# A change to a kernel

A Trainium2 kernel in raw Bass. Each change is traced through the code before it is run; then its result is given, and at the end why.

## The inputs

From the reference program:

~~~python
D_MODEL = 2048
BATCH = 1
SEQ = 256
DEPTH = 2
N_MIXERS = 2
N_HEADS = 16
HEAD_DIM = D_MODEL // N_HEADS
ATTN_WIDTH = N_HEADS * HEAD_DIM
MOBA_BLOCK = 256
MOBA_TOPK = 3
Q_CHUNK = 8
ROPE_THETA = 10000.0
CONV_WIDTH = D_MODEL
CONV_K = 31
RMS_EPS = 1e-6
LN_EPS = 1e-5
NEG = -1e30
N_ATTN_LAYERS = (DEPTH + 1) // 2
N_CONV_LAYERS = DEPTH // 2
kernel_name = "hybrid_moba_conformer_sandwich"
_drawn_inputs = setup_inputs
def setup_inputs(seed: int = 0) -> dict:
    key = jax.random.key(seed)
    ks = jax.random.split(key, 16)
    f32 = jnp.float32
    nrm = lambda k, shape, scale: jax.random.normal(k, shape, f32) * scale
    return {
        "x": nrm(ks[0], (BATCH, SEQ, D_MODEL), 1.0),
        "pre_norm_g": 1.0 + nrm(ks[1], (DEPTH, D_MODEL), 0.05),
        "post_norm_g": 1.0 + nrm(ks[2], (DEPTH, D_MODEL), 0.05),
        "attn_w_in": nrm(ks[3], (N_ATTN_LAYERS, D_MODEL, 4 * ATTN_WIDTH), D_MODEL ** -0.5),
        "attn_w_out": nrm(ks[4], (N_ATTN_LAYERS, ATTN_WIDTH, D_MODEL), ATTN_WIDTH ** -0.5),
        "conv_w_in": nrm(ks[5], (N_CONV_LAYERS, D_MODEL, 3 * CONV_WIDTH), D_MODEL ** -0.5),
        "conv_b_in": nrm(ks[6], (N_CONV_LAYERS, 2 * CONV_WIDTH), 0.02),
        "conv_w_dw": nrm(ks[7], (N_CONV_LAYERS, CONV_K, CONV_WIDTH), CONV_K ** -0.5),
        "conv_b_dw": nrm(ks[8], (N_CONV_LAYERS, CONV_WIDTH), 0.02),
        "conv_ln_g": 1.0 + nrm(ks[9], (N_CONV_LAYERS, CONV_WIDTH), 0.05),
        "conv_ln_b": nrm(ks[10], (N_CONV_LAYERS, CONV_WIDTH), 0.02),
        "conv_w_out": nrm(ks[11], (N_CONV_LAYERS, CONV_WIDTH, D_MODEL), CONV_WIDTH ** -0.5),
        "conv_b_out": nrm(ks[12], (N_CONV_LAYERS, D_MODEL), 0.02),
    }
def setup_inputs(seed=0):
    import zlib
    import numpy as np
    out = dict(_drawn_inputs(seed))
    spreads = {}
    factors = {'conv_b_in': 4.332, 'conv_ln_b': 4.847}
    for name, (base, spread) in spreads.items():
        noise = np.random.default_rng([zlib.crc32(name.encode()), seed]).standard_normal(out[name].shape)
        drawn = base * np.exp(spread * noise) if base else spread * noise
        out[name] = __import__('jax').numpy.asarray(drawn.astype(out[name].dtype))
    for name, factor in factors.items():
        out[name] = (out[name] * factor).astype(out[name].dtype)
    return out
~~~

## The kernel

This version passes the check below. Parts that the changes do not touch are left out, as marked.

~~~python
import numpy as np
from contextlib import ExitStack
import concourse.bass as bass
from concourse import mybir
P = 128
SEQ = 256
D = 2048
MT = SEQ // P
KT = D // P
NCOL = 512
SL_K = 2
SLICES = KT // SL_K
RING = 4
LOADS = 4
G = 4
NG = D // NCOL
HALF = 64
TAPS = 31
PAD = TAPS - 1
UW = PAD + SEQ
SCALE = float(P) ** -0.5
RMS_EPS = 1e-6
LN_EPS = 1e-5
S_QKVZ = 0
S_OUT0 = S_QKVZ + 4 * NG * SLICES
S_AG = S_OUT0 + NG * SLICES
S_Z = S_AG + 2 * NG * SLICES
S_OUT1 = S_Z + NG * SLICES
V_PRE0, V_PRE1, V_BA, V_BG, V_BDW, V_LNG, V_LNB = range(0, 7 * KT, KT)
NPRE = 2 * KT
NVEC = 5 * KT
ROOT_AT = 27
FINAL_AT = (28, 30)
ROWS_AT = (7, 9, 11, 23)
LEAD = 2
SPLIT_AFTER = ((0,), (1,), (2,), (3,), (4, 5), (6,), (7, 8), (9,))
SQUARES_AFTER = (1, 2, 3, 5)
STAGED = 4
OUT_PARTS = ([slice(c, c + NCOL) for c in range(0, D, NCOL)],
             [slice(0, 768), slice(768, 1408), slice(1408, 1792), slice(1792, D)])
DW_ROWS = TAPS * KT // 4
def build(nc, x, pre_g, post_g, w_in0, w_out0, w_in1, b_in, w_dw, b_dw, ln_g, ln_b, w_out1, b_out,
          rope_cos, rope_sin, identity, causal, out):
    f32, f32r = mybir.dt.float32, mybir.dt.float32r
    ALU, ACT, AX = mybir.AluOpType, mybir.ActivationFunctionType, mybir.AxisListType
    ctx = ExitStack()
    with ctx:
        def sem(name):
            return ctx.enter_context(nc.semaphore(name))
        arena = ctx.enter_context(nc.sbuf_tensor("arena", [P, 207 * 256], f32))
        KB = 1024
        base = nc.sbuf_base - 207 * KB
        def at(name, offset, shape, dt=f32):
            size = 4
            for n in shape[1:]:
                size *= n
            if dt == mybir.dt.bfloat16:
                size //= 2
            assert offset + size <= 207 * KB, name
            return nc.alloc_sbuf_tensor_at(name, shape, dt, offset=base + offset)
        raw = at("raw", 0, [P, LOADS, 4, NCOL])
        w_hi = at("w_hi", 32 * KB, [P, RING, SL_K, NCOL], f32r)
        w_lo = at("w_lo", 48 * KB, [P, RING, SL_K, NCOL], f32r)
        xrow = at("xrow", 64 * KB, [P, MT, D])
        A = 80 * KB
        xT_hi = at("xT_hi", A, [P, KT, SEQ], f32r)
        xT_lo = at("xT_lo", A + 16 * KB, [P, KT, SEQ], f32r)
        gpost0 = at("gpost0", A, [P, D])
        B = 112 * KB
# ... lines 70 to 92 left out
        C = 176 * KB
# ... lines 94 to 103 left out
        vec = at("vec", C + 20 * KB, [P, NPRE + NVEC])
# ... lines 105 to 107 left out
        ident = at("ident", C + 24 * KB + 512, [P, P])
# ... lines 109 to 127 left out
        acc = ctx.enter_context(nc.psum_tensor("acc", [P, 2, MT, NCOL], f32))
        X = [ctx.enter_context(nc.psum_tensor(f"X{i}", [P, NCOL], f32)) for i in range(4)]
        raw_ready = [sem(f"raw_ready{i}") for i in range(LOADS)]
        hi_ready = [sem(f"hi_ready{i}") for i in range(RING)]
        lo_ready = [sem(f"lo_ready{i}") for i in range(RING)]
        w_used = [sem(f"w_used{i}") for i in range(RING)]
        first_hi = [sem(f"first_hi{i}") for i in range(RING)]
        first_lo = [sem(f"first_lo{i}") for i in range(RING)]
        first_used = [sem(f"first_used{i}") for i in range(RING)]
        rows_out = sem("rows_out")
        acc_read = sem("acc_read")
        half_in = [sem("half_in0"), sem("half_in1")]
        x0_in = sem("x0_in")
        x_in = [sem(f"x_in{i}") for i in range(NG)]
        ident_in = sem("ident_in")
        pre_in = sem("pre_in")
        vec_in = sem("vec_in")
        dw_in = sem("dw_in")
        rope_in = sem("rope_in")
        gpost0_in = sem("gpost0_in")
        bcast1_in = sem("bcast1_in")
        vec_T = sem("vec_T")
        vec_ready = sem("vec_ready")
        const_set = sem("const_set")
        xT_done = sem("xT_done")
        xhi_ready = sem("xhi_ready")
        xlo_ready = sem("xlo_ready")
# ... lines 155 to 199 left out
        def cols(w):
            return w.rearrange("(t p) n -> p t n", p=P)
        def rounds(first, it, per, s):
            in_loop = first == S_AG and not isinstance(it, int)
            shift = RING if in_loop or first + s >= S_AG + RING else 0
            return it * (per // RING) + (first + s - shift) // RING + 1
        def apart(first, it, s):
            return first == S_AG and isinstance(it, int) and it == 0 and s < RING
        def hi_of(first, it, s):
            return w_first[s][0][:] if apart(first, it, s) else w_hi[:, s % RING]
        def lo_of(first, it, s):
            return w_first[s][1][:] if apart(first, it, s) else w_lo[:, s % RING]
        def units(h, m):
            return SLICES + (RING * m + h + 1 if h < RING else RING + h + 1)
        def loaded(first, it, per, s):
            n = it * (per // 2 // LOADS) + (first + s) // 2 // LOADS + 1
            if first == S_AG:
                return 16 * n + 16 * (n - S_AG // 2 // LOADS)
            return 16 * n + (16 * ((S_Z - S_AG) // 2 // LOADS) if first > S_AG else 0)
        @block.sync
        def _(sp):
            def load(first, it, per, j, w, col):
                u = first // 2 + j
                slot = u % LOADS
                if first or not isinstance(it, int) or it or j >= LOADS:
                    for i in (0, 1):
                        sp.wait_ge(lo_ready[(2 * u + i) % RING],
                                   rounds(first - 2 * LOADS, it, per, 2 * j + i))
                kg = j % 4
                sp.dma_start(raw[:, slot], cols(w)[:, 4 * kg:4 * kg + 4, bass.ds(col, NCOL)]
                             ).then_inc(raw_ready[slot], 16)
            xv = x.rearrange("b (m p) n -> p (b m) n", p=P)
            c = slice(0, SEQ)
            sp.dma_start(xrow[:, :, c], xv[:, :, c]).then_inc(x0_in, 16)
            sp.dma_start(ident[:], identity).then_inc(ident_in, 16)
            wv = cols(w_in0[0])
            def half_load(n, half, done):
                k = 2 * SL_K * n + SL_K * half
                sp.dma_start(raw[:, n, half * SL_K:(half + 1) * SL_K], wv[:, k:k + SL_K, 0:NCOL]).then_inc(done, 16)
            half_load(0, 0, half_in[0])
            c = slice(SEQ, NCOL)
            sp.dma_start(xrow[:, :, c], xv[:, :, c]).then_inc(x_in[0], 16)
            half_load(0, 1, raw_ready[0])
            for n in range(1, NG):
                c = slice(n * NCOL, (n + 1) * NCOL)
                sp.dma_start(xrow[:, :, c], xv[:, :, c]).then_inc(x_in[n], 16)
                if n == 1:
                    half_load(1, 0, half_in[1])
                    half_load(1, 1, raw_ready[1])
                else:
                    load(S_QKVZ, 0, 32, n, w_in0[0], 0)
            for v, rows, src in ((V_BA, 2 * KT, b_in), (V_BDW, KT, b_dw), (V_LNG, KT, ln_g), (V_LNB, KT, ln_b)):
                sp.dma_start(vec_rows[v - NPRE:v - NPRE + rows, :], src.rearrange("l (t c) -> (l t) c", c=P)
                             ).then_inc(vec_in, 16)
            sp.dma_start(cos_t[:], rope_cos).then_inc(rope_in, 16)
            sp.dma_start(sin_t[:], rope_sin).then_inc(rope_in, 16)
            sp.dma_start(mask[:], causal).then_inc(rope_in, 16)
            sp.dma_start(dw_rows[:], w_dw[0].rearrange("k (t c) -> (k t) c", c=P)
                         .rearrange("(q r) c -> r q c", r=DW_ROWS)).then_inc(dw_in, 16)
            for j in range(4, 16):
                load(S_QKVZ, 0, 32, j, w_in0[0], (j // 4) * D)
            with sp.Fori(1, NG) as g:
                for j in range(16):
                    load(S_QKVZ, g, 32, j, w_in0[0], g * NCOL + (j // 4) * D)
            for j in range(16):
                load(S_OUT0, 0, 32, j, w_out0[0], (j // 4) * NCOL)
                if j == 3:
                    sp.wait_ge(w_used[RING - 1], rounds(S_OUT0, 0, 0, -1))
                    sp.dma_start(gpost0[:], post_g[0:1].to_broadcast([P, D])).then_inc(gpost0_in, 16)
            def pair_load(i, j):
                    u = S_AG // 2 + j
                    for r in (0, 1):
                        old = 2 * j + r - 2 * LOADS
                        if not isinstance(i, int):
                            sp.wait_ge(lo_ready[old % RING], rounds(S_AG, i, 16, old))
                        elif 0 <= old < RING:
                            sp.wait_ge(first_lo[old], 1)
                        else:
                            sp.wait_ge(lo_ready[old % RING], rounds(S_AG - 2 * LOADS, 0, 16, 2 * j + r))
                    kg = j % 4
                    for e in (0, 1):
                        sp.dma_start(raw[:, u % LOADS, :, e * SEQ:(e + 1) * SEQ],
                                     cols(w_in1[0])[:, 4 * kg:4 * kg + 4,
                                                    bass.ds(i * NCOL + (j // 4) * SEQ + e * D, SEQ)]
                                     ).then_inc(raw_ready[u % LOADS], 16)
            for j in range(8):
                pair_load(0, j)
# ... lines 287 to 292 left out
            for j in range(16):
                load(S_OUT1, 0, 32, j, w_out1[0], (j // 4) * NCOL)
                if j == 5:
                    sp.wait_ge(fT_done, NG)
                    sp.dma_start(gpost1[:], post_g[1:2].to_broadcast([P, D])).then_inc(bcast1_in, 16)
                    sp.dma_start(bout[:], b_out[0:1].to_broadcast([P, D])).then_inc(bcast1_in, 16)
            ov = out.rearrange("b (m p) n -> p (b m) n", p=P)
            n = 0
            for m in range(MT):
                for c in OUT_PARTS[m]:
                    n += 1
                    sp.wait_ge(o_ready, n)
                    sp.dma_start(ov[:, m, c], xrow[:, m, c]).then_inc(stored, 16)
            sp.wait_ge(stored, 16 * n)
        @block.tensor
        def _(pe):
            def row_products(first, s, m, hi, lo):
                par = ((first + s) // SLICES) % 2
                a, rows = acc[:, par, m], slice(m * P, (m + 1) * P)
                wh, wl = hi_of(first, 0, s), lo_of(first, 0, s)
                for i in range(SL_K):
                    k = SL_K * (s % SLICES) + i
                    nc.tensor.matmul(a, hi[:, k, rows], wh[:, i], start=(k == 0), stop=False)
                    nc.tensor.matmul(a, hi[:, k, rows], wl[:, i], start=False, stop=False)
                    last = nc.tensor.matmul(a, lo[:, k, rows], wh[:, i], start=False, stop=(k == KT - 1))
                return last
            def slice_products(first, it, per, s, hi, lo):
                slot = s % RING
                par = ((first + s) // SLICES) % 2
                pe.wait_ge(lo_ready[slot], rounds(first, it, per, s))
                order = [(i, m) for i in range(SL_K) for m in range(MT)]
                for n, (i, m) in enumerate(order):
# ... lines 325 to 329 left out
                    last = nc.tensor.matmul(a, lo[:, k, rows], w_hi[:, slot, i], start=False,
                                            stop=(k == KT - 1))
                last.then_inc(w_used[slot], 1)
            def pair_T(rows, bank, tile):
                for i in range(2):
                    for m in range(MT):
                        last = nc.tensor.transpose(bank[:, i * SEQ + m * P:i * SEQ + (m + 1) * P],
                                                   rows[:, m, (tile + i) * P:(tile + i + 1) * P], ident[:])
                return last
            def row_T(h, m):
                pe.wait_ge(x1_ready[m], h + 1)
                for i in range(2):
                    last = nc.tensor.transpose(X[h % 4][:, i * SEQ + m * P:i * SEQ + (m + 1) * P],
                                               xrow[:, m, (2 * h + i) * P:(2 * h + i + 1) * P], ident[:])
                last.then_inc(xT_done, 1)
            def acc_free(b):
                o = b - 2
                if 0 <= o < 32:
                    pe.wait_ge(rows_out, o + 1)
                if 16 <= o < 20:
                    pe.wait_ge(acc_read, o - 15)
                if o >= 32:
                    pe.wait_ge(y_ready, MT * (o - 31))
            def input_T(layer, h):
                if layer == 0:
                    if h == 0:
                        pe.wait_ge(x0_in, 16)
                    elif h == 1 or h % 2 == 0:
                        pe.wait_ge(x_in[h // 2], 16)
                    if h == 3:
                        pe.wait_ge(vec_ready, 1)
                    if h >= 4:
                        pe.wait_ge(xlo_ready, h - 3)
                else:
                    for m in range(MT):
                        pe.wait_ge(x1_ready[m], h + 1)
                    pe.wait_ge(xlo_ready, units(h - 4, 1))
                pair_T(xrow, X[h % 4], 2 * h).then_inc(xT_done, 1)
            def staged_products(h):
                slot = h % RING
                n = h + 1
                passes = [(xT_hi, w_hi, ((xhi_ready, n), (hi_ready[slot], rounds(S_QKVZ, 0, 0, h)))),
                          (xT_lo, w_hi, ((xlo_ready, n),)),
                          (xT_hi, w_lo, ((lo_ready[slot], rounds(S_QKVZ, 0, 0, h)),))]
                for p, (xs, ws, needs) in enumerate(passes):
                    for which, count in needs:
                        pe.wait_ge(which, count)
                    for i in range(SL_K):
                        k = SL_K * h + i
                        for m in range(MT):
                            last = nc.tensor.matmul(acc[:, 0, m], xs[:, k, m * P:(m + 1) * P],
                                                    ws[:, slot, i], start=(k == 0 and p == 0), stop=False)
                last.then_inc(w_used[slot], 1)
            def first_block():
                for h in range(SLICES):
                    if h < STAGED:
                        staged_products(h)
                    else:
                        pe.wait_ge(xlo_ready, h + 1)
                        slice_products(S_QKVZ, 0, 32, h, xT_hi, xT_lo)
                    if h + 2 < SLICES:
                        input_T(0, h + 2)
            def keep_clock(n):
                for _ in range(n):
                    nc.tensor.matmul(acc[:, 0, 0], idle[:, 0:P], idle[:], start=True, stop=True)
            pe.wait_ge(const_set, 2)
            keep_clock(6)
            pe.wait_ge(ident_in, 16)
            input_T(0, 0)
            pe.wait_ge(pre_in, 16)
            nc.tensor.transpose(X[3][:, 0:NPRE], pre_rows[:], ident[0:NPRE, 0:NPRE]).then_inc(vec_T, 1)
            keep_clock(5)
            input_T(0, 1)
            first_block()
            def scores(g, h):
                s = X[h]
                nc.tensor.matmul(s[:, P:2 * P], qT[:, h, P:SEQ], kT[:, h, 0:P], start=True, stop=True)
                nc.tensor.matmul(s[:, 0:P], qT[:, h, 0:P], kT[:, h, 0:P], start=True, stop=True)
                nc.tensor.matmul(s[:, 2 * P:3 * P], qT[:, h, P:SEQ], kT[:, h, P:SEQ], start=True, stop=True
                                 ).then_inc(s_done, 1)
            def probs_T(g, h):
                pe.wait_ge(p_ready, G * g + h + 1)
                for i in range(3):
                    last = nc.tensor.transpose(X[h][:, i * P:(i + 1) * P], probs[:, h, i * P:(i + 1) * P], ident[:])
                last.then_inc(pT_done, 1)
            def values(g):
                pe.wait_ge(pT_ready, G * (g + 1))
                pe.wait_ge(rows_out, 4 * g + 3)
                for h in range(G):
                    c = slice(h * P, (h + 1) * P)
                    nc.tensor.matmul(X[0][:, c], pT[:, h, 0:P], v_row[:, 0, c], start=True, stop=True)
                    nc.tensor.matmul(X[1][:, c], pT[:, h, P:2 * P], v_row[:, 0, c], start=True, stop=False)
                    last = nc.tensor.matmul(X[1][:, c], pT[:, h, 2 * P:3 * P], v_row[:, 1, c],
                                            start=False, stop=True)
                last.then_inc(pv_done, 1)
            def gated_T(g):
                pe.wait_ge(u_ready, g + 1)
                pair_T(u_row, X[2], 0)
                pair_T(u_row, X[3], 2).then_inc(uT_done, 1)
            def group(g, first):
                for s in range(SLICES if first else 0, 4 * SLICES):
# ... lines 431 to 443 left out
                    if s == 14:
# ... lines 445 to 449 left out
                        pair_T(q_row, X[0], 0)
                        pair_T(q_row, X[1], 2).then_inc(qT_done, 1)
                    if s == 20:
                        pe.wait_ge(rope_step, 6 * g + 6)
                        if not first:
                            pe.wait_ge(ulo_ready, g)
                        pair_T(k_row, X[2], 0)
                        pair_T(k_row, X[3], 2).then_inc(kT_done, 1)
                    if s == 22:
                        pe.wait_ge(qT_ready, g + 1)
# ... lines 460 to 491 left out
            def first_rows(h, m):
                pe.wait_ge(first_lo[h], 1)
                pe.wait_ge(xlo_ready, units(h, m))
                last = row_products(S_AG, h, m, xT_hi, xT_lo)
                if m:
                    last.then_inc(first_used[h], 1)
# ... lines 498 to 518 left out
            def conv_input_pair(h, buf, first):
                pe.wait_ge(rows_out, 20 + h + 1)
                if not first:
                    pe.wait_ge(sig_ready, h)
                pair_T(ag_row[:, buf], X[0], 0)
                pair_T(ag_row[:, buf], X[1], 2).then_inc(agT_done, 1)
            def two_blocks(i, first):
                for s in range(SLICES if first else 0, 2 * SLICES):
                    if s % SLICES == 0:
                        if first:
                            acc_free(20 + s // SLICES)
                        else:
                            pe.wait_ge(rows_out, 20 + 2 * i + s // SLICES - 1)
                    slice_products(S_AG, i, 16, s, xT_hi, xT_lo)
                    if s == 1 and not first:
                        conv_input_pair(2 * i - 1, 1, False)
                    if s == 9:
                        conv_input_pair(2 * i, 0, first)
# ... lines 537 to 539 left out
            def conv_rows(j):
                pe.wait_ge(conv_done, G * (j + 1))
                if j:
                    pe.wait_ge(c_ready, MT * j)
                else:
                    pe.wait_ge(sig_ready, 2 * NG)
                for m in range(MT):
                    for c in range(G):
                        last = nc.tensor.transpose(X[3 - 3 * m][:, c * P:(c + 1) * P],
                                                   cT[:, G * j + c, m * P:(m + 1) * P], ident[:])
                    last.then_inc(cR_done, 1)
            def final_T(n):
                pe.wait_ge(norm_ready, n + 1)
                pe.wait_ge(rows_out, 28 + n + 1)
                if n:
                    pe.wait_ge(silu_ready, n)
                    pe.wait_ge(t_ready, n)
                for b in range(2):
                    pair_T(c_row, X[b], 4 * n + 2 * b)
                    last = pair_T(z_row1, X[2 + b], 4 * n + 2 * b)
                last.then_inc(fT_done, 1)
# ... lines 561 to 579 left out
            def last_products(m):
                for s in range(4 * SLICES - RING, 4 * SLICES):
                    slot = s % RING
                    pe.wait_ge(lo_ready[slot], rounds(S_OUT1, 0, 0, s))
                    for i in range(SL_K):
                        k = SL_K * (s % SLICES) + i
# ... lines 586 to 590 left out
                                                stop=(k == KT - 1))
                return last
            last_products(0).then_inc(row0_done, 1)
            last_products(1).then_inc(row1_done, 1)
        @block.scalar
        def _(act):
            def high(first, it, per, s):
                u = first // 2 + s // 2
                slot = s % RING
                if isinstance(it, int) and first + it == 0 and s in (0, 2):
                    act.wait_ge(half_in[s // 2], 16)
                else:
                    act.wait_ge(raw_ready[u % LOADS], loaded(first, it, per, s))
                half = s % 2
                if apart(first, it, s):
                    nc.scalar.activation(w_first[s][0][:], raw[:, u % LOADS, 2 * half:2 * half + 2], ACT.Copy
                                         ).then_inc(first_hi[s], 1)
                    return
                if first or not isinstance(it, int) or it or s >= RING:
                    act.wait_ge(w_used[slot], rounds(first, it, per, s) - 1)
                nc.scalar.activation(w_hi[:, slot], raw[:, u % LOADS, 2 * half:2 * half + 2], ACT.Copy
                                     ).then_inc(hi_ready[slot], 1)
            def block_rows(first, it, per, s, dst, scale, func=ACT.Copy):
                act.wait_ge(w_used[RING - 1], rounds(first, it, per, s))
                par = ((first + s) // SLICES) % 2
                for m in range(MT):
                    last = nc.scalar.activation(dst[:, m], acc[:, par, m], func, scale=scale[:, m:m + 1])
                last.then_inc(rows_out, 1)
            def row_high(h, m):
                act.wait_ge(xT_done, units(h, m))
                if h == RING - 1:
                    act.wait_ge(acc_read, NG)
                for c in range(2):
                    t = 2 * h + c
                    last = nc.scalar.activation(
                        xT_hi[:, t, m * P:(m + 1) * P], X[h % 4][:, c * SEQ + m * P:c * SEQ + (m + 1) * P], ACT.Copy,
                        scale=vec[:, V_PRE1 + t:V_PRE1 + t + 1])
                last.then_inc(xhi_ready, 1)
            def input_high(layer, n, vcol):
                act.wait_ge(xT_done, units(n, 1) if layer else n + 1)
                for c in range(2):
                    t = 2 * n + c
                    last = nc.scalar.activation(
                        xT_hi[:, t], X[n % 4][:, c * SEQ:(c + 1) * SEQ], ACT.Copy,
                        scale=vec[:, vcol + t:vcol + t + 1])
                last.then_inc(xhi_ready, 1)
            def squares(junk, row, m, n, before):
                if before:
                    act.wait_ge(ssq_ready, before)
                nc.scalar.activation(junk, row, ACT.Square, accum_out=ssq[:, m, n:n + 1]).then_inc(ssq_ready, 1)
            act.dma_start(pre_rows[:], pre_g.rearrange("l (t c) -> (l t) c", c=P)).then_inc(pre_in, 16)
            act.wait_ge(vec_T, 1)
            nc.scalar.activation(vec[:, 0:NPRE], X[3][:, 0:NPRE], ACT.Copy).then_inc(vec_ready, 1)
            act.wait_ge(vec_ready, 1)
            def input_squares(junk, n, m, before):
                squares(junk, xrow[:, m, n * NCOL:(n + 1) * NCOL], m, n, before)
            act.wait_ge(x0_in, 16)
            for h in range(SLICES):
                input_high(0, h, V_PRE0)
                for s in SPLIT_AFTER[h]:
                    high(S_QKVZ, 0, 32, s)
                if h in SQUARES_AFTER:
                    n = SQUARES_AFTER.index(h)
                    act.wait_ge(x_in[n // 2], 16)
                    input_squares(junk0[:], n // 2, n % 2, n)
            for n in range(len(SQUARES_AFTER), SLICES):
                act.wait_ge(x_in[n // 2], 16)
                input_squares(junk0[:], n // 2, n % 2, n)
            def heads_high(g):
                act.wait_ge(uT_done, g + 1)
                for b in range(2):
                    last = nc.scalar.activation(uT_hi[:, bass.ds(g * 4 + 2 * b, 2)], X[2 + b][:], ACT.Copy)
                last.then_inc(uhi_ready, 1)
            def group_end(s, g):
                if s == 3:
                    if not (isinstance(g, int) and g == 0):
                        act.wait_ge(u_ready, g)
                    block_rows(S_QKVZ, g, 32, 31, z_row, rms[0], ACT.Silu)
                if s == 7:
                    heads_high(g)
            def exponentials(g, h, first):
                if h == 0 and not first:
                    act.wait_ge(pT_done, G * g)
                act.wait_ge(negmax_ready, G * g + h + 1)
                for m in range(MT):
                    c = slice(0, P) if m == 0 else slice(P, 3 * P)
                    last = nc.scalar.activation(probs[:, h, c], X[h][:, c], ACT.Exp, bias=neg_max[:, h, m:m + 1],
                                                scale=SCALE, accum_out=row_sum[:, h, m:m + 1])
                last.then_inc(p_ready, 1)
            def group(g, first):
                for s in range(SLICES + LEAD if first else 0, 4 * SLICES):
# ... lines 682 to 684 left out
                    if s == 12 and first:
                        act.wait_ge(vec_T, 2)
                        nc.scalar.activation(vec[:, NPRE:NPRE + NVEC], X[1][:, 0:NVEC], ACT.Copy)
                        nc.scalar.activation(taps[:], X[0][:, 0:TAPS * KT], ACT.Copy).then_inc(vec_ready, 1)
                    if s == 11:
                        if first:
# ... lines 691 to 713 left out
            def out0_squares(n):
                for m in range(MT):
                    if n == NG - 1 and m == 0:
                        act.wait_ge(row0_done, 1)
                    else:
                        act.wait_ge(w_used[RING - 1], rounds(S_OUT0, 0, 0, 8 * n + 7))
                    squares(junk1[:], acc[:, n % 2, m], m, n, 8 + MT * n + m)
                    if n == NG - 1 and m == 0:
                        row_high(0, 0)
                        row_high(1, 0)
                act.wait_ge(ssq_ready, 8 + MT * (n + 1))
                act.sem_inc(rows_out, 1)
# ... lines 726 to 734 left out
            def row_squares(n, m):
                act.wait_ge(x1_ready[m], 2 * n + 2)
                input_squares(junk2[:], n, m, 16 + NG * m + n)
# ... lines 738 to 761 left out
            def conv_input_parts(h, buf, first):
                act.wait_ge(agT_done, h + 1)
                if not first:
                    act.wait_ge(gated, h - 1)
                for c in range(2):
                    last = nc.scalar.activation(u_pad[:, bass.ds(h * 2 + c, 1), PAD:UW],
                                                X[0][:, c * SEQ:(c + 1) * SEQ], ACT.Identity,
                                                bias=vec[:, bass.ds(h * 2 + V_BA + c, 1)])
                for c in range(2):
                    last = nc.scalar.activation(sig[:, buf, c], X[1][:, c * SEQ:(c + 1) * SEQ], ACT.Sigmoid,
                                                bias=vec[:, bass.ds(h * 2 + V_BG + c, 1)])
                last.then_inc(sig_ready, 1)
# ... lines 774 to 806 left out
            def affine_silu(n):
                act.wait_ge(fT_done, n + 1)
                if n:
                    act.wait_ge(vlo_ready, n)
                for c in range(4):
                    t = 4 * n + c
                    last = nc.scalar.activation(t_buf[:, c], X[c // 2][:, (c % 2) * SEQ:(c % 2 + 1) * SEQ], ACT.Silu,
                                                scale=vec[:, V_LNG + t:V_LNG + t + 1],
                                                bias=vec[:, V_LNB + t:V_LNB + t + 1])
                last.then_inc(silu_ready, 1)
            def final_high(n):
                act.wait_ge(t_ready, n + 1)
                nc.scalar.activation(vT_hi[:, 4 * n:4 * n + 4], t_buf[:], ACT.Copy).then_inc(vhi_ready, 1)
            def out1_squares(n):
                for m in range(MT):
                    act.wait_ge(y_ready, MT * n + m + 1)
                    squares(junk1[:], y1[:, m, n * NCOL:(n + 1) * NCOL], m, n, 24 + MT * n + m)
# ... lines 824 to 835 left out
        def _(dve):
            def low(first, it, per, s):
                u = first // 2 + s // 2
                slot = s % RING
                half = s % 2
                if apart(first, it, s):
                    dve.wait_ge(first_hi[s], 1)
                else:
                    dve.wait_ge(hi_ready[slot], rounds(first, it, per, s))
                nc.vector.tensor_tensor(lo_of(first, it, s), raw[:, u % LOADS, 2 * half:2 * half + 2],
                                        hi_of(first, it, s).bitcast(f32), ALU.subtract
                                        ).then_inc(first_lo[s] if apart(first, it, s) else lo_ready[slot], 1)
            def row_low(h, m):
                dve.wait_ge(xhi_ready, units(h, m))
                for c in range(2):
                    t, rows = 2 * h + c, slice(m * P, (m + 1) * P)
                    last = nc.vector.scalar_tensor_tensor(
                        out=xT_lo[:, t, rows], in0=X[h % 4][:, c * SEQ + m * P:c * SEQ + (m + 1) * P],
                        scalar=vec[:, V_PRE1 + t:V_PRE1 + t + 1], in1=xT_hi[:, t, rows].bitcast(f32),
                        op0=ALU.mult, op1=ALU.subtract)
                last.then_inc(xlo_ready, 1)
            def input_low(layer, n, vcol):
                dve.wait_ge(xhi_ready, units(n, 1) if layer else n + 1)
                for c in range(2):
                    t = 2 * n + c
                    last = nc.vector.scalar_tensor_tensor(
                        out=xT_lo[:, t], in0=X[n % 4][:, c * SEQ:(c + 1) * SEQ],
                        scalar=vec[:, vcol + t:vcol + t + 1], in1=xT_hi[:, t].bitcast(f32),
                        op0=ALU.mult, op1=ALU.subtract)
                last.then_inc(xlo_ready, 1)
            def mean_square(first):
                nc.vector.tensor_scalar(mean_sq, first, 1.0 / D, RMS_EPS, ALU.mult, ALU.add).then_inc(ms_ready, 1)
            def mean_of_parts(ready, count):
                dve.wait_ge(ssq_ready, ready)
                nc.vector.reduce_sum(mean_sum, ssq, AX.X).then_inc(sum_ready, 1)
                dve.wait_ge(sum_ready, count)
                mean_square(mean_sum)
            for h in range(SLICES):
                input_low(0, h, V_PRE0)
                for s in SPLIT_AFTER[h]:
                    low(S_QKVZ, 0, 32, s)
            dve.wait_ge(rope_in, 48)
            mean_of_parts(8, 1)
            def gate_outputs(g):
                dve.wait_ge(pv_done, g + 1)
                dve.wait_ge(rows_out, 4 * (g + 1))
                dve.wait_ge(inv_ready, g + 1)
                for m in range(MT):
                    for h in range(G):
                        c = slice(h * P, (h + 1) * P)
                        last = nc.vector.scalar_tensor_tensor(
                            out=u_row[:, m, c], in0=X[m][:, c], scalar=inv_sum[:, h, m:m + 1], in1=z_row[:, m, c],
                            op0=ALU.mult, op1=ALU.mult)
                last.then_inc(u_ready, 1)
            def heads_low(g):
                dve.wait_ge(uhi_ready, g + 1)
                for b in range(2):
                    t = bass.ds(g * 4 + 2 * b, 2)
                    last = nc.vector.tensor_tensor(uT_lo[:, t], X[2 + b][:].rearrange("p (t r) -> p t r", t=2),
                                                   uT_hi[:, t].bitcast(f32), ALU.subtract)
                last.then_inc(ulo_ready, 1)
            def group_end(s, g):
                if s == 4:
                    gate_outputs(g)
                if s == 7:
                    heads_low(g)
            def maxima(g, h):
                dve.wait_ge(s_done, G * g + h + 1)
                diagonal = X[h][:].rearrange("p (i t k) -> p i t k", i=2, t=2)[:, :, 0]
                nc.vector.tensor_tensor(diagonal, diagonal, mask[:].rearrange("p (i k) -> p i k", i=1)
                                        .to_broadcast([P, 2, P]), ALU.add).then_inc(masked, 1)
                dve.wait_ge(masked, G * g + h + 1)
                nc.vector.reduce_max(row_max[:, h, 0:1], X[h][:, 0:P], AX.X)
                nc.vector.reduce_max(row_max[:, h, 1:2], X[h][:, P:3 * P], AX.X).then_inc(max_ready, 1)
                dve.wait_ge(max_ready, G * g + h + 1)
                nc.vector.tensor_scalar(neg_max[:, h], row_max[:, h], -SCALE, None, ALU.mult
                                        ).then_inc(negmax_ready, 1)
# ... lines 913 to 930 left out
            def out0_rows(n, ms=(0, 1)):
                if n == 0:
                    dve.wait_ge(gpost0_in, 16)
                for m in ms:
                    dve.wait_ge(ssq_ready, 8 + MT * n + m + 1)
                    c = slice(n * NCOL, (n + 1) * NCOL)
                    last = nc.vector.tensor_tensor(y0[:, m, c], acc[:, n % 2, m], gpost0[:, c], ALU.mult)
                    if m == 1:
                        last.then_inc(acc_read, 1)
# ... lines 940 to 946 left out
            low(S_AG, 0, 16, RING - 1)
            def mean_but_last(ready, count):
                dve.wait_ge(ssq_ready, ready)
                nc.vector.reduce_sum(mean_sum, ssq[:, :, 0:NG - 1], AX.X).then_inc(sum_ready, 1)
                dve.wait_ge(sum_ready, count)
                nc.vector.tensor_scalar(mean_part, mean_sum, 1.0 / D, RMS_EPS, ALU.mult, ALU.add
                                        ).then_inc(part_ready, 1)
            def mean_with_last(ready, part):
                dve.wait_ge(ssq_ready, ready)
                dve.wait_ge(part_ready, part)
                nc.vector.scalar_tensor_tensor(out=mean_sq, in0=ssq[:, :, NG - 1], scalar=1.0 / D, in1=mean_part,
                                               op0=ALU.mult, op1=ALU.add).then_inc(ms_ready, 1)
            mean_but_last(14, 2)
            def residual(c, r, y, done):
                for m in range(MT):
                    last = nc.vector.scalar_tensor_tensor(
                        out=xrow[:, m, c], in0=y[:, m, c], scalar=rms[r][:, m:m + 1], in1=xrow[:, m, c],
                        op0=ALU.mult, op1=ALU.add)
                last.then_inc(done, 1)
            def row_mean(m):
                dve.wait_ge(ssq_ready, 15 + m)
                dve.wait_ge(part_ready, 1)
                nc.vector.scalar_tensor_tensor(out=mean_sq[:, m:m + 1], in0=ssq[:, m, NG - 1:NG], scalar=1.0 / D,
                                               in1=mean_part[:, m:m + 1], op0=ALU.mult, op1=ALU.add
                                               ).then_inc(ms_ready, 1)
            def row_residual(m, hs):
                for h in hs:
                    c = slice(h * SEQ, (h + 1) * SEQ)
                    nc.vector.scalar_tensor_tensor(
                        out=xrow[:, m, c], in0=y0[:, m, c], scalar=rms[1][:, m:m + 1], in1=xrow[:, m, c],
                        op0=ALU.mult, op1=ALU.add).then_inc(x1_ready[m], 1)
# ... lines 978 to 1054 left out
            def out1_biased(n, m):
                if n == NG - 1:
                    if m == 0:
                        dve.wait_ge(row0_done, 2)
                    else:
                        dve.wait_ge(row1_done, 1)
                else:
                    dve.wait_ge(w_used[RING - 1], rounds(S_OUT1, 0, 0, 8 * n + 7))
                if n == 0:
                    dve.wait_ge(bcast1_in, 32)
                c = slice(n * NCOL, (n + 1) * NCOL)
                nc.vector.tensor_tensor(y1[:, m, c], acc[:, n % 2, m], bout[:, c], ALU.add).then_inc(y_ready, 1)
            def out1_gained(n, m):
                dve.wait_ge(y_ready, MT * n + m + 1)
                c = slice(n * NCOL, (n + 1) * NCOL)
                nc.vector.tensor_tensor(yg1[:, m, c], y1[:, m, c], gpost1[:, c], ALU.mult).then_inc(yg_ready, 1)
# ... lines 1071 to 1080 left out
            def last_residual(m, c):
                nc.vector.scalar_tensor_tensor(
                    out=xrow[:, m, c], in0=yg1[:, m, c], scalar=rms[3][:, m:m + 1], in1=xrow[:, m, c],
                    op0=ALU.mult, op1=ALU.add).then_inc(o_ready, 1)
            def last_mean(ready, m):
                dve.wait_ge(ssq_ready, ready)
                dve.wait_ge(part_ready, 2)
                nc.vector.scalar_tensor_tensor(out=mean_sq[:, m:m + 1], in0=ssq[:, m, NG - 1:NG], scalar=1.0 / D,
                                               in1=mean_part[:, m:m + 1], op0=ALU.mult, op1=ALU.add
                                               ).then_inc(ms_ready, 1)
# ... lines 1091 to 1107 left out
            def inverse_root(out_, in_, power, ready, count, done):
                pool.wait_ge(ready, count)
                nc.gpsimd.tensor_tensor(out_, in_, power, ALU.pow).then_inc(done, 1)
# ... lines 1111 to 1134 left out
            def low(first, it, per, s):
                u = first // 2 + s // 2
                slot = s % RING
                half = s % 2
                pool.wait_ge(hi_ready[slot], rounds(first, it, per, s))
                nc.gpsimd.tensor_tensor(w_lo[:, slot], raw[:, u % LOADS, 2 * half:2 * half + 2],
                                        w_hi[:, slot].bitcast(f32), ALU.subtract).then_inc(lo_ready[slot], 1)
# ... lines 1142 to 1159 left out
_ROPE_THETA = 10000.0
def kernel(x, pre_norm_g, post_norm_g, attn_w_in, attn_w_out, conv_w_in, conv_b_in, conv_w_dw, conv_b_dw,
# ... lines 1162 to 1173 left out
        identity=np.eye(P, dtype=np.float32), causal=np.triu(np.full((P, P), -1e30, np.float32), 1))
    nc = bacc.Bacc("TRN2", target_bir_lowering=False, num_devices=1)
    arrays, args = {}, {}
    for name, value in ins.items():
        a = np.ascontiguousarray(value)
        arrays[f"in_{name}"] = a
        args[name] = nc.dram_tensor(f"in_{name}", a.shape, mybir.dt.from_np(a.dtype), kind="ExternalInput").ap()
    args["out"] = nc.dram_tensor("out", (1, SEQ, D), mybir.dt.float32, kind="ExternalOutput").ap()
# ... lines 1182 to 1185 left out
~~~

## The check

Each version is built for the chip and then run in the instruction-level simulator with its race detector on. The run must end, and the outputs must be finite and agree with the reference within bounds. A version can fail by a data race, a semaphore race, a deadlock, NaN or inf, wrong values, a read of memory that it has not written, or a refusal by the build. The simulator fills memory that was never written with NaN and refuses most reads of bytes that still belong to an earlier tile. The race detector takes semaphore waits and drains, with what follows from them, as order. Queue order serves between TensorE's matmuls and transposes, except in the row-tile case below; on another engine it does not order a compute instruction's write after an earlier compute instruction's read, whatever the distance. It also counts as data races, when nothing orders them, two engines on one PSUM bank and 32-partition quadrant, reads included; two matmuls from different row tiles of one tiling mode into one bank and quadrant; and two Pool instructions in which different Q7 cores both read or both write the same 16 partitions, the cores being counted from each operand's start partition. A wait on an engine's compute instruction covers its earlier compute instructions. Most reads of SBUF or PSUM bytes last written under another tensor's name are refused, padding included.

## Change 1, to the kernel above

~~~diff
--- before.py
+++ after.py
@@ -33,7 +33,8 @@
 FINAL_AT = (28, 30)
 ROWS_AT = (7, 9, 11, 23)
 LEAD = 2
-SPLIT_AFTER = ((0,), (1,), (2,), (3,), (4, 5), (6,), (7, 8), (9,))
+SPLIT_AFTER = ((), (), (2,), (3,), (4, 5), (6,), (7, 8), (9,))
+FINE = 2
 SQUARES_AFTER = (1, 2, 3, 5)
 STAGED = 4
 OUT_PARTS = ([slice(c, c + NCOL) for c in range(0, D, NCOL)],
@@ -136,9 +137,11 @@
         first_used = [sem(f"first_used{i}") for i in range(RING)]
         rows_out = sem("rows_out")
         acc_read = sem("acc_read")
-        half_in = [sem("half_in0"), sem("half_in1")]
-        x0_in = sem("x0_in")
-        x_in = [sem(f"x_in{i}") for i in range(NG)]
+        tile_in = [sem(f"tile_in{i}") for i in range(2 * FINE - 1)]
+        half_in = sem("half_in")
+        x_in = [sem(f"x_in{i}") for i in range(6)]
+        tile_xhi, tile_xlo = sem("tile_xhi"), sem("tile_xlo")
+        tile_whi, tile_wlo = sem("tile_whi"), sem("tile_wlo")
         ident_in = sem("ident_in")
         pre_in = sem("pre_in")
         vec_in = sem("vec_in")
@@ -211,6 +214,10 @@
             return w_first[s][1][:] if apart(first, it, s) else w_lo[:, s % RING]
         def units(h, m):
             return SLICES + (RING * m + h + 1 if h < RING else RING + h + 1)
+        def x_chunk(h):
+            return h if h < 4 else 2 + h // 2
+        def of_tile(t, even, pair, count):
+            return (even, t // 2 + 1) if t % 2 == 0 else (pair, count)
         def loaded(first, it, per, s):
             n = it * (per // 2 // LOADS) + (first + s) // 2 // LOADS + 1
             if first == S_AG:
@@ -229,25 +236,28 @@
                 sp.dma_start(raw[:, slot], cols(w)[:, 4 * kg:4 * kg + 4, bass.ds(col, NCOL)]
                              ).then_inc(raw_ready[slot], 16)
             xv = x.rearrange("b (m p) n -> p (b m) n", p=P)
-            c = slice(0, SEQ)
-            sp.dma_start(xrow[:, :, c], xv[:, :, c]).then_inc(x0_in, 16)
-            sp.dma_start(ident[:], identity).then_inc(ident_in, 16)
             wv = cols(w_in0[0])
-            def half_load(n, half, done):
-                k = 2 * SL_K * n + SL_K * half
-                sp.dma_start(raw[:, n, half * SL_K:(half + 1) * SL_K], wv[:, k:k + SL_K, 0:NCOL]).then_inc(done, 16)
-            half_load(0, 0, half_in[0])
-            c = slice(SEQ, NCOL)
-            sp.dma_start(xrow[:, :, c], xv[:, :, c]).then_inc(x_in[0], 16)
-            half_load(0, 1, raw_ready[0])
-            for n in range(1, NG):
-                c = slice(n * NCOL, (n + 1) * NCOL)
-                sp.dma_start(xrow[:, :, c], xv[:, :, c]).then_inc(x_in[n], 16)
-                if n == 1:
-                    half_load(1, 0, half_in[1])
-                    half_load(1, 1, raw_ready[1])
-                else:
-                    load(S_QKVZ, 0, 32, n, w_in0[0], 0)
+            def x_load(first, last):
+                c = slice(first * SEQ, (last + 1) * SEQ)
+                sp.dma_start(xrow[:, :, c], xv[:, :, c]).then_inc(x_in[x_chunk(first)], 16)
+            def w_load(n, first, last, done):
+                k = 2 * SL_K * n
+                sp.dma_start(raw[:, n, first:last + 1], wv[:, k + first:k + last + 1, 0:NCOL]).then_inc(done, 16)
+            x_load(0, 0)
+            w_load(0, 0, 0, tile_in[0])
+            w_load(0, 1, 1, tile_in[1])
+            x_load(1, 1)
+            w_load(0, 2, 2, tile_in[2])
+            w_load(0, 3, 3, raw_ready[0])
+            x_load(2, 2)
+            w_load(1, 0, 1, half_in)
+            x_load(3, 3)
+            w_load(1, 2, 3, raw_ready[1])
+            x_load(4, 5)
+            load(S_QKVZ, 0, 32, 2, w_in0[0], 0)
+            x_load(6, 7)
+            load(S_QKVZ, 0, 32, 3, w_in0[0], 0)
+            load(S_QKVZ, 0, 32, 4, w_in0[0], D)
             for v, rows, src in ((V_BA, 2 * KT, b_in), (V_BDW, KT, b_dw), (V_LNG, KT, ln_g), (V_LNB, KT, ln_b)):
                 sp.dma_start(vec_rows[v - NPRE:v - NPRE + rows, :], src.rearrange("l (t c) -> (l t) c", c=P)
                              ).then_inc(vec_in, 16)
@@ -256,7 +266,7 @@
             sp.dma_start(mask[:], causal).then_inc(rope_in, 16)
             sp.dma_start(dw_rows[:], w_dw[0].rearrange("k (t c) -> (k t) c", c=P)
                          .rearrange("(q r) c -> r q c", r=DW_ROWS)).then_inc(dw_in, 16)
-            for j in range(4, 16):
+            for j in range(5, 16):
                 load(S_QKVZ, 0, 32, j, w_in0[0], (j // 4) * D)
             with sp.Fori(1, NG) as g:
                 for j in range(16):
@@ -352,10 +362,7 @@
                     pe.wait_ge(y_ready, MT * (o - 31))
             def input_T(layer, h):
                 if layer == 0:
-                    if h == 0:
-                        pe.wait_ge(x0_in, 16)
-                    elif h == 1 or h % 2 == 0:
-                        pe.wait_ge(x_in[h // 2], 16)
+                    pe.wait_ge(x_in[x_chunk(h)], 16)
                     if h == 3:
                         pe.wait_ge(vec_ready, 1)
                     if h >= 4:
@@ -380,8 +387,29 @@
                             last = nc.tensor.matmul(acc[:, 0, m], xs[:, k, m * P:(m + 1) * P],
                                                     ws[:, slot, i], start=(k == 0 and p == 0), stop=False)
                 last.then_inc(w_used[slot], 1)
+            def tile_products(t):
+                slot = t // 2
+                n = t // 2 + 1
+                passes = [(xT_hi, w_hi, (of_tile(t, tile_xhi, xhi_ready, n), of_tile(t, tile_whi, hi_ready[slot], 1))),
+                          (xT_lo, w_hi, (of_tile(t, tile_xlo, xlo_ready, n),)),
+                          (xT_hi, w_lo, (of_tile(t, tile_wlo, lo_ready[slot], 1),))]
+                for p, (xs, ws, needs) in enumerate(passes):
+                    for which, count in needs:
+                        pe.wait_ge(which, count)
+                    for m in range(MT):
+                        last = nc.tensor.matmul(acc[:, 0, m], xs[:, t, m * P:(m + 1) * P], ws[:, slot, t % 2],
+                                                start=(t == 0 and p == 0), stop=False)
+                if t % 2:
+                    last.then_inc(w_used[slot], 1)
             def first_block():
-                for h in range(SLICES):
+                tile_products(0)
+                input_T(0, 1)
+                tile_products(1)
+                tile_products(2)
+                input_T(0, 2)
+                tile_products(3)
+                input_T(0, 3)
+                for h in range(FINE, SLICES):
                     if h < STAGED:
                         staged_products(h)
                     else:
@@ -395,11 +423,10 @@
             pe.wait_ge(const_set, 2)
             keep_clock(6)
             pe.wait_ge(ident_in, 16)
-            input_T(0, 0)
             pe.wait_ge(pre_in, 16)
             nc.tensor.transpose(X[3][:, 0:NPRE], pre_rows[:], ident[0:NPRE, 0:NPRE]).then_inc(vec_T, 1)
+            input_T(0, 0)
             keep_clock(5)
-            input_T(0, 1)
             first_block()
             def scores(g, h):
                 s = X[h]
@@ -597,8 +624,8 @@
             def high(first, it, per, s):
                 u = first // 2 + s // 2
                 slot = s % RING
-                if isinstance(it, int) and first + it == 0 and s in (0, 2):
-                    act.wait_ge(half_in[s // 2], 16)
+                if isinstance(it, int) and first + it == 0 and s == 2:
+                    act.wait_ge(half_in, 16)
                 else:
                     act.wait_ge(raw_ready[u % LOADS], loaded(first, it, per, s))
                 half = s % 2
@@ -638,23 +665,42 @@
                 if before:
                     act.wait_ge(ssq_ready, before)
                 nc.scalar.activation(junk, row, ACT.Square, accum_out=ssq[:, m, n:n + 1]).then_inc(ssq_ready, 1)
+            act.dma_start(ident[:], identity).then_inc(ident_in, 16)
             act.dma_start(pre_rows[:], pre_g.rearrange("l (t c) -> (l t) c", c=P)).then_inc(pre_in, 16)
             act.wait_ge(vec_T, 1)
             nc.scalar.activation(vec[:, 0:NPRE], X[3][:, 0:NPRE], ACT.Copy).then_inc(vec_ready, 1)
             act.wait_ge(vec_ready, 1)
             def input_squares(junk, n, m, before):
                 squares(junk, xrow[:, m, n * NCOL:(n + 1) * NCOL], m, n, before)
-            act.wait_ge(x0_in, 16)
+            def wait_columns(n):
+                for i in sorted({x_chunk(2 * n), x_chunk(2 * n + 1)}):
+                    act.wait_ge(x_in[i], 16)
+            def tile_high(t):
+                h, c = t // 2, t % 2
+                act.wait_ge(xT_done, h + 1)
+                nc.scalar.activation(xT_hi[:, t], X[h][:, c * SEQ:(c + 1) * SEQ], ACT.Copy,
+                                     scale=vec[:, V_PRE0 + t:V_PRE0 + t + 1]
+                                     ).then_inc(xhi_ready if c else tile_xhi, 1)
+                if t == 2 * FINE - 1:
+                    act.wait_ge(raw_ready[0], 16)
+                else:
+                    act.wait_ge(tile_in[t], 16)
+                nc.scalar.activation(w_hi[:, h, c], raw[:, 0, t], ACT.Copy
+                                     ).then_inc(hi_ready[h] if c else tile_whi, 1)
             for h in range(SLICES):
-                input_high(0, h, V_PRE0)
+                if h < FINE:
+                    tile_high(2 * h)
+                    tile_high(2 * h + 1)
+                else:
+                    input_high(0, h, V_PRE0)
                 for s in SPLIT_AFTER[h]:
                     high(S_QKVZ, 0, 32, s)
                 if h in SQUARES_AFTER:
                     n = SQUARES_AFTER.index(h)
-                    act.wait_ge(x_in[n // 2], 16)
+                    wait_columns(n // 2)
                     input_squares(junk0[:], n // 2, n % 2, n)
             for n in range(len(SQUARES_AFTER), SLICES):
-                act.wait_ge(x_in[n // 2], 16)
+                wait_columns(n // 2)
                 input_squares(junk0[:], n // 2, n % 2, n)
             def heads_high(g):
                 act.wait_ge(uT_done, g + 1)
@@ -870,8 +916,24 @@
                 nc.vector.reduce_sum(mean_sum, ssq, AX.X).then_inc(sum_ready, 1)
                 dve.wait_ge(sum_ready, count)
                 mean_square(mean_sum)
+            def tile_low(t):
+                h, c = t // 2, t % 2
+                ready, n = of_tile(t, tile_xhi, xhi_ready, h + 1)
+                dve.wait_ge(ready, n)
+                nc.vector.scalar_tensor_tensor(
+                    out=xT_lo[:, t], in0=X[h][:, c * SEQ:(c + 1) * SEQ], scalar=vec[:, V_PRE0 + t:V_PRE0 + t + 1],
+                    in1=xT_hi[:, t].bitcast(f32), op0=ALU.mult, op1=ALU.subtract
+                    ).then_inc(xlo_ready if c else tile_xlo, 1)
+                ready, n = of_tile(t, tile_whi, hi_ready[h], 1)
+                dve.wait_ge(ready, n)
+                nc.vector.tensor_tensor(w_lo[:, h, c], raw[:, 0, t], w_hi[:, h, c].bitcast(f32), ALU.subtract
+                                        ).then_inc(lo_ready[h] if c else tile_wlo, 1)
             for h in range(SLICES):
-                input_low(0, h, V_PRE0)
+                if h < FINE:
+                    tile_low(2 * h)
+                    tile_low(2 * h + 1)
+                else:
+                    input_low(0, h, V_PRE0)
                 for s in SPLIT_AFTER[h]:
                     low(S_QKVZ, 0, 32, s)
             dve.wait_ge(rope_in, 48)
~~~

### Trace

1. Hunks in order.
   - `SPLIT_AFTER` loses slices 0 and 1; `FINE = 2` is new.
   - Semaphores: `half_in` becomes a single one, `x0_in` goes, `x_in` grows to 6, and `tile_in[0..2]`, `tile_xhi`, `tile_xlo`, `tile_whi`, `tile_wlo` are new.
   - Helpers `x_chunk` and `of_tile` are new.
   - SP: x and first-weight loads are cut finer, into `xrow` and `raw` slot 0; j = 4 is issued earlier.
   - PE: `input_T` waits on `x_in[x_chunk(h)]`; `tile_products(t)` for t = 0..3 writes `acc[:, 0, m]`; `first_block` and the prologue are reordered (`X[0..3]`).
   - ACT: `high` waits on `half_in` for s = 2 only; `ident` is loaded from this queue; `wait_columns` and `tile_high` are new (`xT_hi`, `w_hi` slots 0 and 1, reads of `X[0]`, `X[1]`).
   - DVE: `tile_low` is new (`xT_lo`, `w_lo`, reads of `X[0]`, `X[1]`).

2. x chunks. `x_chunk` gives 0,1,2,3 for h = 0..3, 4 for h = 4,5 and 5 for h = 6,7. The calls `x_load(0,0)`, `(1,1)`, `(2,2)`, `(3,3)`, `(4,5)`, `(6,7)` increment `x_in[0..5]` once each by 16. `wait_columns(0)` waits on {0,1}, (1) on {2,3}, (2) on {4}, (3) on {5}. Each NCOL stretch of `xrow` is covered before its squares.

3. Weight tiles. `w_load(0,t,t,...)` fills `raw[:, 0, t]` from k tile t. Waits are `tile_in[0..2]` at 16 and `raw_ready[0]` at 16 for t = 3. In `tile_high`, h = t // 2 and c = t % 2, so t = 2 lands in `w_hi[:, 1, 0]`, which is slice 1's first half. Slice 2 uses `raw[:, 1, 0:2]` and `half_in`. Slice 3 waits for `raw_ready[1]` at `loaded(0,0,32,3)` = 16, which `w_load(1,2,3,...)` gives. Both raw slots still receive one 16 in this round, so later `loaded` values hold.

4. Does the earlier `load(..., 4, ..., D)` overwrite slot 0 too soon? It waits for `lo_ready[0]` and `lo_ready[1]` at `rounds(-8,0,32,8)` = 1 and `rounds(-8,0,32,9)` = 1. Those come from `tile_low(1)` and `tile_low(3)`. The DVE's earlier reads are covered by that wait, and `tile_low` itself waits for `tile_whi` or `hi_ready`, which covers ACT's reads of `raw`. The slot is free.

5. Can that wait stall SP for ever, since vectors, rope and `dw` loads now follow it? `tile_low(3)` needs x chunks 0 and 1, `tile_in`, `raw_ready[0]`, `ident_in` and `pre_in`. SP issued its part earlier, and ACT issues the last two before its first wait. DVE asks for `rope_in` only after all the first lows. No cycle.

6. PE and ACT order by hand.
   - PE: `input_T(0,0)` takes `xT_done` to 1, then tile 0 waits for `tile_xhi`, `tile_whi`, `tile_xlo`, `tile_wlo` at 1.
   - `input_T(0,1)` takes it to 2. Tile 1 waits for `xhi_ready` 1, `hi_ready[0]` 1, `xlo_ready` 1, `lo_ready[0]` 1.
   - Tile 2 waits for the tile semaphores at 2. Tile 3 waits for `xhi_ready` 2, `hi_ready[1]` 1, `xlo_ready` 2, `lo_ready[1]` 1.
   - ACT's t = 2 needs `xT_done` 2, which precedes tile 1 on PE. `input_high(0,2)` needs 3, given after tile 2.
   - Then h = 2..7 runs `staged_products(2)`, `staged_products(3)` and the others, with `input_T(0,4..7)`. Nothing circular.

7. Counts carried on. `w_used[0]` and `w_used[1]` each get one increment, at t = 1 and t = 3, so `high` for s = 4, waiting for 1, is met. `xlo_ready` reaches 2 after the fine part, so `input_T(0,4)`, waiting for 1, protects `X[0]`: that increment comes from t = 1, the last DVE read of the bank, which itself follows ACT's reads.

8. Accumulation. Start is set only for t = 0, p = 0, for m = 0 and m = 1, which are two different banks of `acc`. `staged_products(2)` has k = 4 and no start. The groups are the same sums in a new order. `keep_clock(5)` writes `acc[:, 0, 0]` before them on TensorE, and the start overwrites it.

9. `X[3]`: the gain transpose now precedes `input_T(0,0)`, after both `ident_in` and `pre_in`. ACT copies it, and `input_T(0,3)` waits for `vec_ready` 1. `vec` is read by ACT after its own `vec_ready` wait and by DVE after an ACT increment. Closed.

10. PSUM reads of the halves of `X[0]`. `X{i}` is `[P, NCOL]` fp32, 2048 bytes, so both halves lie in one bank, on all four quadrants. ACT's queue holds:
    - `tile_high(0)`: wait `xT_done` 1, read `X[0][:, 0:256]`, increment `tile_xhi`; wait `tile_in[0]`, copy the weights;
    - `tile_high(1)`: `act.wait_ge(xT_done, 1)`, read `X[0][:, 256:512]`.

    DVE's queue holds `tile_low(0)`: wait `tile_xhi` 1, then `scalar_tensor_tensor` with `in0=X[0][:, 0:256]`.

    Question: what orders DVE's read of columns 0..255 against ACT's read of columns 256..511? DVE's read follows ACT's first read only. ACT's second waits for `xT_done`, already 1, and the weight copy between waits for a DMA, `tile_in[0]`. No ACT wait names `tile_xlo`, `tile_wlo` or any semaphore that follows DVE's read. In the other direction `tile_low(0)` waits only for `tile_xhi`, which precedes ACT's second read. Neither order is enforced.

11. Does this count, both being reads of disjoint columns? The Trainium skill's PSUM page states that ScalarE and VectorE on one bank and 32-partition quadrant at once raise `PSUM_COLLISION`, reads against reads and disjoint columns included. The check names reads too. The removed path had no such pair: `input_high` read both halves before its single `xhi_ready` increment, and `input_low` started after it.

12. The same for h = 1: `tile_low(2)` reads `X[1][:, 0:256]` after `tile_xhi` 2, while `tile_high(3)` waits only for `xT_done` 2 and reads `X[1][:, 256:512]`. A second unordered pair. For h ≥ 2, `input_high` and `input_low` are ordered again.

13. Remaining places. `w_hi[:, h, c]`, `raw[:, 0, t]` and the bitcast are plain `[P, 512]` operands in SBUF; the new PSUM operands are one tensor input per DVE instruction. The semaphores printed grow by 7. The left-out lines (among them parts of group, slice_products, kernel, conv_tap, rotate, two_blocks, last_products) are not guessed at; the pair in step 10 lies wholly in printed code.

14. Weighing. Values, counts, buffer reuse and progress all come out whole, so deadlock, NaN and wrong values are unlikely. The unordered ACT and DVE accesses to bank `X[0]` exist on every schedule, at the very start of the run, since no semaphore joins them. The expected first failure is a data race reported as a PSUM bank conflict between `tile_low(0)` and `tile_high(1)`.

Verdict before the run: it fails with a data race (chance of passing: 4 in 100).

### Result

The version failed with a data race.

~~~text
PsumBankConflict: PSUM bank conflict (core 0): DVE READ(X0) and the earlier Activation READ(X0) both use PSUM bank 4, partitions 0-31, and nothing orders them: the earlier instruction is Activation instruction #6 and engine DVE is only synchronized with Activation instructions through #4.
Prior Instruction I-3690 : ACT Activation wait:S[xT_done]>=1 out=[dt.float32r@xT_hi_53_set+256:[[4096, 128], [1, 256]]] in=[dt.float32@X0_set+256:[[512, 128], [1, 256]], 0, dt.float32@vec_88_set+1:[[112, 128], [1, 1]], 0] func=ActivationFunctionType.Copy  update:S[xhi_ready]++1
Current Instruction I-4803 : DVE TensorScalarPtr wait:S[tile_xhi]>=1 out=[dt.float32r@xT_lo_54_set:[[4096, 128], [1, 256]]] in=[dt.float32@X0_set:[[512, 128], [1, 256]], dt.float32@vec_88_set:[[112, 128], [1, 1]], dt.float32@xT_hi_53_set:[[4096, 128], [1, 256]]] op0=AluOpType.mult reverse0=False op1=AluOpType.subtract reverse1=False apply_transpose=False is_tensor_scalar_addr=False is_scalar_tensor_tensor=True is_tensor_tensor_scan=False negate_second_output=False  update:S[tile_xlo]++1
~~~

## Trying a fix

Step 10 found this fault: the earlier Activation READ at `X0_set+256`, instruction #6, is `tile_high(1)`; the DVE READ at `X0_set` is `tile_low(0)`, synchronized through #4 only. Step 12's `X[1]` pair needs the same order: ACT's odd read must wait for `tile_xlo` at `h + 1`.

~~~diff
--- before.py
+++ after.py
@@ -679,4 +679,6 @@
                 h, c = t // 2, t % 2
                 act.wait_ge(xT_done, h + 1)
+                if c:
+                    act.wait_ge(tile_xlo, h + 1)
                 nc.scalar.activation(xT_hi[:, t], X[h][:, c * SEQ:(c + 1) * SEQ], ACT.Copy,
                                      scale=vec[:, V_PRE0 + t:V_PRE0 + t + 1]
~~~

ACT reads the first half, DVE follows through `tile_xhi`, ACT's second read follows through `tile_xlo`, and DVE's second through `xhi_ready`; both banks are covered. The new risk is a cycle, but `tile_low(2 * h)` needs only ACT increments issued before `tile_high(2 * h + 1)`: at h = 1 these include `hi_ready[0]`. No count changes. What remains is a second fault in the reordered start or in left-out lines. Chance of passing: 90 in 100.

The patched version passed the check.

The run confirms that with the new wait no race is left in the simulator; the patched version was not run on a chip. It cures the fault in `X[0]` and puts the same order on the `X[1]` pair of step 12, which no run tested alone. It gives up ACT's freedom to start an odd tile's read before DVE has finished the even tile's. The finer tiles and loads stay, and no further printed place needs mending.

## Why change 1 failed

The rule is the check's: two engines on one PSUM bank and 32-partition quadrant count as a data race, reads included, unless something orders them. The Trainium skill's PSUM page agrees. Before the change, one `xhi_ready` increment after ACT's reads of both halves kept DVE out of the bank until ACT had finished there.

On a chip the kernel would be at risk when the two reads overlap in time, and such reads mostly return wrong data; how often they overlap was not measured.

The trace in hindsight. Step 10 decided it: it names the same two reads as the message and shows that neither direction is ordered. Step 11 gives the rule that makes reads of disjoint columns count.

Recounted: six x chunks, `rounds` of 1 for the j = 4 load, `loaded` of 16 for slice 3, `xlo_ready` at 2 after the fine part, and 14 new semaphores against 7 removed, so growth of 7.

Step 12's second pair, in `X[1]`, was not reported by the failing run; the patched version orders it too. The patched version keeps the banks, loads and counts of the failing one, so its pass also bears out steps 2 to 8 in the simulator. Its one addition to the order in step 6 is that ACT's t = 1 and t = 3 now wait for `tile_xlo` at 1 and 2. Step 13 set the left-out lines aside; the pair and the verdict do not rest on them.

To carry over. When one increment that followed all of an engine's accesses to a PSUM bank and quadrant is split into finer ones, check that something still orders each access of the engine released by the first against each access that the other engine has yet to make there. Disjoint columns, and both sides only reading, do not excuse it.
